# A change to a kernel

A Trainium2 kernel in raw Bass. Each change is traced through the code before it is run; then its result is given, and at the end why.

## The inputs

From the reference program:

~~~python
D_MODEL = 1024
BATCH = 1
SEQ = 256
DEPTH = 2
DEC_BATCH = 8
DEC_SEQ = 4
PAST_LEN = 1024
PAGE_SIZE = 128
HG_HEADS = 4
HG_DIM = 128
HG_WIDTH = HG_HEADS * HG_DIM
SSM_HEADS = 8
SSM_HEAD_DIM = 64
SSM_WIDTH = SSM_HEADS * SSM_HEAD_DIM
SSM_GROUPS = 2
SSM_STATE = 128
SSM_CONV = 4
SSM_CONV_DIM = SSM_WIDTH + 2 * SSM_GROUPS * SSM_STATE
ATT_WINDOWS = (128, 512, 2048)
ATT_DILATIONS = (1, 4, 16)
ATT_N_GROUPS = 3
ATT_HEADS = 4
ATT_HEAD_DIM = 64
ATT_WIDTH = ATT_HEADS * ATT_HEAD_DIM
ATT_KEYS = 128
ATT_BLOCK = 128
ATT_SCALE = ATT_HEAD_DIM ** -0.5
SCAN_CHUNK = 64
OFF_HG = 0
OFF_SSM = OFF_HG + 4 * HG_WIDTH
OFF_ATT = OFF_SSM + SSM_WIDTH + SSM_CONV_DIM + SSM_HEADS
OFF_GATE = OFF_ATT + ATT_N_GROUPS * 3 * ATT_WIDTH
N_IN = OFF_GATE + 3 * D_MODEL
D_FF = 11 * D_MODEL // 4
N_EXPERTS = 8
TOP_K = 2
D_FF_EXPERT = 7 * D_MODEL // 2
N_DENSE = (DEPTH + 1) // 2
N_MOE = DEPTH // 2
EPS = 1e-6
kernel_name = 'hybrid_hgrn2_ssd_dilated_decoder_step'
~~~

The reference program's inputs, by name, type and shape:

~~~text
x_prompt: float32 [1, 256, 1024]
x_sample: float32 [8, 4, 1024]
state_hgrn: float32 [2, 8, 4, 128, 128]
state_ssm: float32 [2, 8, 8, 64, 128]
state_conv: float32 [2, 8, 3, 1024]
cache_kv_w128: float32 [2, 8, 128, 2, 4, 64]
cache_kv_w512: float32 [2, 8, 512, 2, 4, 64]
cache_kv_w2048: float32 [2, 8, 1024, 2, 4, 64]
w_in: float32 [2, 1024, 8968]
mix_norm: float32 [2, 1024]
hgrn_lb_logits: float32 [2, 512]
hgrn_norm: float32 [2, 128]
ssm_conv_w: float32 [2, 4, 1024]
ssm_conv_b: float32 [2, 1024]
ssm_dt_bias: float32 [2, 8]
ssm_a_log: float32 [2, 8]
ssm_d: float32 [2, 8]
ssm_norm: float32 [2, 512]
att_q_norm: float32 [2, 3, 64]
att_k_norm: float32 [2, 3, 64]
w_out_hgrn: float32 [2, 512, 1024]
w_out_ssm: float32 [2, 512, 1024]
w_out_att: float32 [2, 256, 1024]
w_o: float32 [2, 1024, 1024]
ffn_norm: float32 [2, 1024]
w_ffn_up: float32 [1, 1024, 5632]
w_ffn_down: float32 [1, 2816, 1024]
w_router: float32 [1, 1024, 8]
w_moe_up: float32 [1, 8, 1024, 7168]
w_moe_down: float32 [1, 8, 3584, 1024]
~~~

## The kernel

This version passes the check below. Parts that the changes do not touch are left out, as marked.

~~~python
from contextlib import ExitStack
import concourse.bass as bass
from concourse import mybir
F32 = mybir.dt.float32
I32 = mybir.dt.int32
U32 = mybir.dt.uint32
ALU = mybir.AluOpType
ACT = mybir.ActivationFunctionType
AX = mybir.AxisListType
P = 128
D = 1024
KT = D // P
TP, DB, DS = 256, 8, 4
TS = DB * DS
T = TP + TS
DEPTH = 2
HH, SH, AH = 4, 8, 4
AG = 3
CONV = 4
TAIL = CONV - 1
NEXP = 8
FF = 11 * D // 4
FE = 7 * D // 2
EPS = 1e-6
NEG = -1e30
LN_MIN = 1e-19
SCALE = 64 ** -0.5
OFF_SSM = 4 * HH * P
OFF_DT = OFF_SSM + 512 + 1024
OFF_ATT = OFF_DT + SH
N_IN = OFF_ATT + AG * 3 * 256 + 3 * D
BLK = [(0, 128), (128, 128), (256, 32)]
LEVELS = [1, 2, 4, 8, 16, 32, 64, 128]
PADW = TAIL + TP
PADT = PADW + DB * (TAIL + DS)
CW = PADT - TAIL
SLAB = 4096
RING = 3
MRING = 7
NCH = FE // 512
NDT = FF // P
V_MIX, V_FFN, V_CW, V_CB, V_SN, V_HN, V_LB, V_QN, V_KN, V_N = 0, 8, 16, 48, 56, 60, 61, 65, 68, 71
NS_HG, NS_SSM, NS_AG, NS_OUT, NS_WO = 4, 3, 11, 3, 2
NS_MIX = NS_HG + NS_SSM + NS_AG + NS_OUT + NS_WO
NS_DUP, NS_DDN = 11, 8
NS_DENSE = NS_DUP + NS_DDN
PER = dict(
# ... lines 48 to 59 left out
def hybrid_decoder(nc, x_prompt, x_sample, state_hgrn, state_ssm, state_conv, cache_kv_w128, cache_kv_w512,
# ... lines 61 to 66 left out
    with ctx:
        def sb(name, shape, dt=F32):
            return ctx.enter_context(nc.sbuf_tensor(name, shape, dt))
        def sem(name):
            return ctx.enter_context(nc.semaphore(name))
# ... lines 72 to 75 left out
        xT = sb("xT", [P, KT, T])
        hT = sb("hT", [P, KT, T])
        arena = sb("arena", [P, 14720])
        def view(base, at, *shape):
            n = 1
            for s in shape:
                n *= s
            v = base[:, at:at + n]
            if len(shape) == 2:
                v = v.rearrange("p (a b) -> p a b", a=shape[0])
            elif len(shape) == 3:
                v = v.rearrange("p (a b c) -> p a b c", a=shape[0], b=shape[1])
            return v
# ... lines 89 to 96 left out
        G = view(arena, A0, 4, T)
# ... lines 98 to 145 left out
        yrows = view(arena, 0, 3, D)
        htok = view(arena, 0, 3, D)
        Pm = view(arena, 3072, 3, P)
        Pc = view(arena, 3456, 3, P)
        Cm = arena[:, 3840:3840 + T]
        hg = view(arena, 4128, KT, P)
        ex = [arena[:, 5152 + 512 * i:5664 + 512 * i] for i in range(2)]
        hid = [arena[:, 6176 + 512 * i:6688 + 512 * i] for i in range(2)]
        hidT = [view(arena, 7200 + 512 * i, 4, P) for i in range(2)]
        yb = arena[:, 8224:9248]
        lg = view(arena, 9248, 3, NEXP)
        top = view(arena, 9272, 3, NEXP)
        topi = view(arena, 9296, 3, NEXP).bitcast(U32)
        topf = view(arena, 9320, 3, NEXP)
        pick = view(arena, 9344, 2, NEXP)
        chosen = view(arena, 9360, 3, NEXP)
        comb = view(arena, 9384, 3, NEXP)
        rank = view(arena, 9408, 3, NEXP)
        rw = view(arena, 9432, 3, 4)
        chosenT = arena[0:NEXP, 9444:9444 + T]
        placeT = arena[0:NEXP, 9732:9732 + T]
        rcount = arena[0:1, 10020:10024]
        rounds = arena[0:1, 10024:10025].bitcast(I32)
        wr = view(arena, 10032, KT, NEXP)
        assert 12576 + 4 * T <= 14720
        sc = [view(arena, 4608 + 768 * i, 2, 384) for i in range(2)]
        PT = [view(arena, 6144 + 768 * i, 2, 384) for i in range(2)]
# ... lines 173 to 182 left out
        iota = sb("iota", [P, P])
# ... lines 184 to 196 left out
        bank = [ctx.enter_context(nc.psum_tensor(f"bank{i}", [P, 512], F32)) for i in range(8)]
        signals = {name: sem(name) for name in PER}
        raised = dict.fromkeys(PER, 0)
        def at(name, L, k=1):
            return signals[name], L * PER[name] + k
        def up(name):
            raised[name] += 1
            return signals[name], 1
# ... lines 205 to 218 left out
        def job(key, b):
            assert key not in jobs, key
            jobs[key] = (b, fills[b])
            fills[b] += 1
        acc_n = [0]
        def acc_job(key):
            job(key, 5 + acc_n[0] % 3)
            acc_n[0] += 1
        def level_banks(i):
            return (0, 1, 2) if i % 2 == 0 else (3, 4, 2)
        def level_end(L, i):
            return ("lvl", L, i, 0 if i == 7 else 2 if LEVELS[i] < DS else 1)
# ... lines 231 to 324 left out
        def plan_dense(L):
            job(("norm", L, 1), 0)
            for s in range(NS_DUP):
                for t in range(4):
                    acc_job(("up", L, s, t))
            for m in range(KT):
                acc_job(("down", L, m))
# ... lines 332 to 352 left out
        def filled(key):
            b, n = jobs[key]
            return bank_filled[b], n + 1
        def drained(key):
            b, n = jobs[key]
            return bank_drained[b], n + 1
        def psum(key):
            return bank[jobs[key][0]]
        slabs = []
        def rows_slab(w, r0, nr, c0, nc_):
            v = w[r0 * P:(r0 + nr) * P, c0:c0 + nc_].rearrange("(k p) n -> p k n", p=P)
            h = nr // 2
            return [(0, v[:, 0:h, :]), (h * nc_, v[:, h:nr, :])]
# ... lines 366 to 393 left out
        NSLAB = len(slabs)
        def slab(n, nr, w):
            return slot[n % RING][:, 0:nr * w].rearrange("p (k n) -> p k n", k=nr)
        def tail4(v):
            return v.rearrange("p (b i) -> p b i", i=DS)
        def load_rounds(eng):
            eng.wait_ge(rounds_ready, 1)
            return eng.value_load(rounds, min_val=1, max_val=-(-T // P))
        block = ctx.enter_context(nc.Block())
        LOOP = dict(m_sel=1, m_gathered=3, m_hg=2, m_weights=1, m_gu=14, m_exp=7, m_hid=7, m_turned=7, m_hidT=7,
                    m_down=7, m_y=2, m_scattered=8, m_added=8)
        loop_signals = {name: sem(name) for name in LOOP}
        loop_raised = dict.fromkeys(LOOP, 0)
        w_router_in, rounds_ready, rank_moved, dve_loop, chosen_exp, chosen_exped, chosen_ready, places_ready = map(
            sem, ("w_router_in", "rounds_ready", "rank_moved", "dve_loop", "chosen_exp", "chosen_exped",
                  "chosen_ready", "places_ready"))
        NDVE = 5 + 3 * NCH
        def lat(name, it, k):
            return loop_signals[name], (it + 1) * LOOP[name] + k
        def lup(name):
            loop_raised[name] += 1
            return loop_signals[name], 1
        def advance(eng, *names):
            for name in names:
                eng.sem_inc(loop_signals[name], LOOP[name])
# ... lines 419 to 425 left out
        PERSLOT = len(eslabs) // MRING
        def eslot(n):
            return (n + RING) % MRING
        def eslab_in(it, n):
            q = eslot(n)
            before = len(range(q, NSLAB, RING)) if q < RING else 0
            return slab_in[q], 32 * (before + it * PERSLOT + n // MRING + 1)
        def eslab_used(it, n):
            kind, c = eslabs[n]
            if kind == "d":
                return lat("m_down", it, c + 1)
            return lat("m_gu", it, 2 * c + (1 if kind == "g" else 2))
# ... lines 438 to 468 left out
        def _(pool):
            count = [0]
            def step(ins):
                count[0] += 1
                ins.then_inc(pool_order, 1)
                pool.wait_ge(pool_order, count[0])
            def say(ins, name, L, k=1):
                ins.then_inc(*up(name))
                pool.wait_ge(*at(name, L, k))
# ... lines 478 to 538 left out
            cI = hT[:, 3, 0:TS].bitcast(I32)
            gp.iota(cI, pattern=[[1, TS]], base=0, channel_multiplier=0).then_inc(consts_ready, 1)
            def store(dst, src):
                pool.dma_start(dst, src).then_inc(stored, 16)
                stores[0] += 1
            def hst_store(dst, src):
                pool.dma_start(dst, src).then_inc(st_out, 16)
            for L in range(DEPTH):
# ... lines 547 to 639 left out
                for which in range(2):
                    for b in range(DB):
# ... lines 642 to 653 left out
                        c2048 = cache_kv_w2048[L, b].rearrange("(m r) two h d -> m r two (h d)", r=16)
                        pool.dma_start(dst[:, 0, :], c128[:, which, :]).then_inc(k_in[b % 2], 16)
                        pool.dma_start(dst[:, 1:5, :], c512[:, :, which, :]).then_inc(k_in[b % 2], 16)
                        pool.dma_start(dst[0:64, 5:9, :], c2048[:, 0:4, which, :]).then_inc(k_in[b % 2], 16)
                for m in range(KT):
                    pool.wait_ge(*drained(("out", L, 2, m)))
# ... lines 660 to 671 left out
        def _(pe):
# ... lines 673 to 675 left out
            def open_bank(key):
                b, n = jobs[key]
                assert opened[b] == n, key
                opened[b] += 1
                if n > 0:
                    pe.wait_ge(bank_drained[b], n)
                return bank[b]
            def close_bank(ins, key):
                ins.then_inc(bank_filled[jobs[key][0]], 1)
            def put(out, lhsT, rhs, start=True, stop=True):
                return mm(out, lhsT, rhs, start=start, stop=stop, skip_group_check=True)
            def turn(out, in_):
                k, m = in_.shape
                if m == P:
                    return nc.tensor.transpose(out, in_, ident[0:k, 0:k])
                return put(out, in_, ident[0:k, 0:k])
            def take_slab(nr, w):
                n = n_slab[0]
                pe.wait_ge(slab_in[n % RING], 32 * (n // RING + 1))
                return slab(n, nr, w)
            def contract(key, w, c0, nk, src, width=P):
                acc = open_bank(key)
                for k in range(nk):
                    ins = put(acc[0:width, 0:T], w[:, k, c0:c0 + width], src[:, k, :], k == 0, k == nk - 1)
                return ins
            def proj_slab(L, keys, between=None, nk=KT, src=None):
                w = take_slab(nk, P * len(keys))
                for i, key in enumerate(keys):
                    ins = contract(key, w, P * i, nk, hT if src is None else src)
                    close_bank(ins, key)
                    if between is not None and i < len(keys) - 1:
                        between(i)
                n_slab[0] += 1
                if between is not None:
                    between(len(keys) - 1)
            def mean_over_features(L, which):
                acc = open_bank(("norm", L, which))
                pe.wait_ge(*at("x_squared", L, which + 1))
                for k in range(KT):
                    ins = put(acc[:, 0:T], ones[:, :], hT[:, k, :], k == 0, k == KT - 1)
                close_bank(ins, ("norm", L, which))
            def token_rows(key, src, blk, tiles):
                t0, n = BLK[blk]
                acc = open_bank(key)
                for i, m in enumerate(tiles):
                    ins = turn(acc[0:n, P * i:P * i + P], src[:, m, t0:t0 + n])
                close_bank(ins, key)
# ... lines 723 to 788 left out
            def ssd_rows(L):
# ... lines 790 to 810 left out
                for g in range(2):
                    acc = open_bank(("cb", L, g))
                    B, C = xs[:, 4 + g, :], xs[:, 6 + g, :]
# ... lines 814 to 816 left out
            def ssd_head(L, h):
                acc = open_bank(("wdecay", L, h))
                close_bank(put(acc[:, 0:T], sel[:, h, :], dts[0:SH, 2, :]), ("wdecay", L, h))
# ... lines 820 to 868 left out
            def qk_norms(L):
                for g in range(AG):
                    for k in range(4):
                        acc = open_bank(("qk_m", L, g, k))
                        if k == 0:
                            pe.wait_ge(*at("qk_sq", L, g + 1))
                        close_bank(put(acc[:, 0:T], pairs[:, :], qsq[:, k, :]), ("qk_m", L, g, k))
                for g in range(AG):
                    pe.wait_ge(*at("qk_ready", L, g + 1))
                    for b in range(3):
                        token_rows(("kvtok", L, g, b), att, b, range(6 * g + 2, 6 * g + 6))
            def scores(L, n):
                h, tb = n // 2, n % 2
                j, r = h // 2, 64 * (h % 2)
                for k in range(tb + 1):
                    acc = open_bank(("sc", L, n, k))
                    for g in range(AG):
                        ins = put(acc[:, P * g:P * g + P], att[r:r + 64, 6 * g + j, P * tb:P * tb + P],
                                  att[r:r + 64, 6 * g + 2 + j, P * k:P * k + P])
                    close_bank(ins, ("sc", L, n, k))
# ... lines 889 to 1011 left out
                    def between(i):
                        if s < 4 and i % 2 == 1:
                            level(L, 2 * s + i // 2)
                            if 2 * s + i // 2 == 0:
                                level(L, "same")
# ... lines 1017 to 1122 left out
            for k in range(6):
                pe.wait_ge(*drained(("htok", k // 2, k % 2)))
            pe.wait_ge(*drained(("place", 0)))
            pe.wait_ge(*drained(("count", 0)))
            advance(pe, "m_gathered", "m_gu", "m_turned", "m_down", "m_scattered")
            G_, U_, T_, Y_ = (bank[0], bank[1]), (bank[2], bank[3]), bank[4], (bank[5], bank[6])
            sbanks = (7, 4, 0, 1, 2, 3, 7, 4)
            nr = load_rounds(pe)
            with pe.Fori(0, nr) as r:
                with pe.Fori(0, NEXP) as e:
                    it = r * NEXP + e
                    pe.wait_ge(*lat("m_added", it, 0))
                    pe.wait_ge(*lat("m_sel", it, 1))
                    for half in range(2):
                        for i in range(4):
                            m = 4 * half + i
                            for b, (t0, n) in enumerate(BLK):
                                ins = put(bank[half][:, P * i:P * i + P], htok[0:n, b, P * m:P * m + P], Pm[0:n, b, :],
                                          b == 0, b == 2)
                        ins.then_inc(*lup("m_gathered"))
                    for b, (t0, n) in enumerate(BLK):
                        ins = turn(bank[2][:, t0:t0 + n], Pc[0:n, b, :])
                    ins.then_inc(*lup("m_gathered"))
                    for c in range(NCH + 1):
                        if c < NCH:
                            if c == 0:
                                pe.wait_ge(*lat("m_hg", it, 2))
                                pe.wait_ge(*lat("m_weights", it, 1))
                            if c >= 2:
                                pe.wait_ge(*lat("m_hid", it, c - 1))
                            for which, bb in (("g", G_), ("u", U_)):
                                n = eslabs.index((which, c))
                                pe.wait_ge(*eslab_in(it, n))
                                w = slot[eslot(n)].rearrange("p (k n) -> p k n", k=KT)
                                for k in range(KT):
                                    ins = put(bb[c % 2][:, :], hg[:, k, :], w[:, k, :], k == 0, k == KT - 1)
                                ins.then_inc(*lup("m_gu"))
                        if c > 0:
                            d = c - 1
                            pe.wait_ge(*lat("m_hid", it, d + 1))
                            if d > 0:
                                pe.wait_ge(*lat("m_hidT", it, d))
                            for i in range(4):
                                ins = turn(T_[:, P * i:P * i + P], hid[d % 2][:, P * i:P * i + P])
                            ins.then_inc(*lup("m_turned"))
                            n = eslabs.index(("d", d))
                            pe.wait_ge(*eslab_in(it, n))
                            pe.wait_ge(*lat("m_hidT", it, d + 1))
                            w = slot[eslot(n)].rearrange("p (k n) -> p k n", k=4)
                            for i in range(4):
                                for half in range(2):
                                    ins = put(Y_[half][:, :], hidT[d % 2][:, i, :], w[:, i, 512 * half:512 * half + 512],
                                              d == 0 and i == 0, d == NCH - 1 and i == 3)
                            ins.then_inc(*lup("m_down"))
                    pe.wait_ge(*lat("m_y", it, 2))
                    for m, q in enumerate(sbanks):
                        if m >= 6:
                            pe.wait_ge(*lat("m_added", it, m - 5))
                        put(bank[q][:, 0:T], yb[:, P * m:P * m + P], Cm).then_inc(*lup("m_scattered"))
            pe.wait_ge(*lat("m_added", (nr - 1) * NEXP + NEXP - 1, 8))
# ... lines 1183 to 1186 left out
        def _(act):
            count = [0]
            def step(ins):
                count[0] += 1
                ins.then_inc(act_order, 1)
                act.wait_ge(act_order, count[0])
            def say(ins, name, L, k=1):
                ins.then_inc(*up(name))
                act.wait_ge(*at(name, L, k))
            def empty(ins, key):
                ins.then_inc(bank_drained[jobs[key][0]], 1)
                act.wait_ge(*drained(key))
            def fn(out, in_, f, **kw):
                return nc.scalar.activation(out, in_, f, **kw)
            def copy_out(out, key, src):
                act.wait_ge(*filled(key))
                empty(fn(out, src, ACT.Copy), key)
            def features_mean(L, which):
                if L > 0 and which == 0:
                    act.wait_ge(*drained(("down", L - 1, KT - 1)))
# ... lines 1207 to 1216 left out
            def level_decay(L, i):
                act.wait_ge(*at("lvl_dist", L, i + 1))
                w = T if LEVELS[i] <= 16 else TP
                say(fn(dist[:, :, 0:w], dist[:, :, 0:w], ACT.Exp), "lvl_decay", L, i + 1)
# ... lines 1221 to 1266 left out
            def ssd_decays(L, h):
                act.wait_ge(*drained(("wdecay", L, h)))
                w = wb[h % 2]
                step(fn(w[:, 0:384], w[:, 0:384], ACT.Exp))
                say(fn(w[0:TS, 384:416], w[0:TS, 384:416], ACT.Exp), "w_exp", L, h + 1)
# ... lines 1272 to 1396 left out
            def dense(L):
                features_mean(L, 1)
                for s in range(NS_DUP):
                    for t in range(2):
                        key = ("up", L, s, t)
                        if s >= 2:
                            act.wait_ge(*drained(("up", L, s - 2, 2 + t)))
                        act.wait_ge(*filled(key))
                        ins = fn(ffe[s % 2][:, t, :], psum(key)[:, 0:T], ACT.Exp, scale=-1.0)
                        ins.then_inc(up_exp, 1)
                        act.wait_ge(up_exp, 2 * s + t + 1)
# ... lines 1408 to 1441 left out
            advance(act, "m_hg", "m_exp", "m_hidT", "m_y")
            nr = load_rounds(act)
            with act.Fori(0, nr) as r:
                with act.Fori(0, NEXP) as e:
                    it = r * NEXP + e
                    act.wait_ge(*lat("m_gu", it, 0))
                    for half in range(2):
                        act.wait_ge(*lat("m_gathered", it, half + 1))
                        fn(hg[:, 4 * half:4 * half + 4, :].rearrange("p a b -> p (a b)"), bank[half][:, :],
                           ACT.Copy).then_inc(*lup("m_hg"))
                    for c in range(NCH + 1):
                        if c < NCH:
                            act.wait_ge(*lat("m_hid", it, max(c - 1, 0)))
                            act.wait_ge(*lat("m_gu", it, 2 * c + 1))
                            fn(ex[c % 2], bank[c % 2][:, :], ACT.Exp, scale=-1.0).then_inc(*lup("m_exp"))
                        if c > 0:
                            d = c - 1
                            act.wait_ge(*lat("m_turned", it, d + 1))
                            act.wait_ge(*lat("m_down", it, max(d - 1, 0)))
                            fn(hidT[d % 2].rearrange("p a b -> p (a b)"), bank[4][:, :], ACT.Copy
                               ).then_inc(*lup("m_hidT"))
                    act.wait_ge(*lat("m_scattered", it, 0))
                    act.wait_ge(*lat("m_down", it, NCH))
                    for half in range(2):
                        fn(yb[:, 512 * half:512 * half + 512], bank[5 + half][:, :], ACT.Copy).then_inc(*lup("m_y"))
            for b, (t0, n) in enumerate(BLK):
                for k in range(2):
                    key = ("y", b, k)
                    copy_out(yrows[0:n, b, 512 * k:512 * k + 512], key, psum(key)[0:n, :])
        @block.vector
        def _(dve):
            count = [0]
            ve = nc.vector
            def step(ins):
                count[0] += 1
                ins.then_inc(dve_order, 1)
                dve.wait_ge(dve_order, count[0])
            def say(ins, name, L, k=1):
                ins.then_inc(*up(name))
                dve.wait_ge(*at(name, L, k))
            def empty(ins, key):
                ins.then_inc(bank_drained[jobs[key][0]], 1)
                dve.wait_ge(*drained(key))
            def tt(out, a, b, op):
                return ve.tensor_tensor(out, a, b, op)
            def sigmoid_of_exp(v):
                step(ve.tensor_scalar(v, v, 1.0, None, ALU.add))
                step(ve.reciprocal(v, v))
            def normalise(L, which):
                dve.wait_ge(*at("rstd_ready", L, which + 1))
                v = V_MIX if which == 0 else V_FFN
                for m in range(KT):
                    ins = ve.scalar_tensor_tensor(hT[:, m, :], xT[:, m, :], vecs[:, L, v + m:v + m + 1], rstd,
                                                  ALU.mult, ALU.mult)
                    if m < KT - 1:
                        step(ins)
                    else:
                        say(ins, "h_ready", L, which + 1)
# ... lines 1500 to 1593 left out
            def gate_tiles(L, s):
                a, b = max(4 * s, 18), min(4 * s + 4, 42)
                dve.wait_ge(*drained(("proj", L, 28 + b - 1)))
                for t in range(b - a):
                    dve.wait_ge(*drained(("proj", L, 28 + a + t)))
                sigmoid_of_exp(gates[:, a - 18:b - 18, :])
# ... lines 1600 to 1670 left out
            def ssd_head(L, h):
                key = ("wdecay", L, h)
                dve.wait_ge(*filled(key))
                w, a = wb[h % 2], psum(key)
                if h == 0:
                    dve.wait_ge(*drained(("tokc", L)))
                step(ve.tensor_scalar(w[:, 0:TP], a[:, 0:TP], tokc[:, 0, 0, h:h + 1], 0.0, ALU.subtract, ALU.min))
                step(ve.tensor_scalar(w[:, TP:384], a[:, P:TP], tokc[:, 1, 0, h:h + 1], 0.0, ALU.subtract, ALU.min))
                empty(ve.tensor_scalar(w[0:TS, 384:416], a[0:TS, TP:T], tokc[0:TS, 2, 0, h:h + 1], 0.0,
                                       ALU.subtract, ALU.min), key)
            def ssd_y(L, j):
                key = ("ssm_y", L, j)
                dve.wait_ge(*filled(key))
                empty(ve.scalar_tensor_tensor(yT[:, j, :], xs[:, j, :], dskip[:, L, j:j + 1], psum(key)[:, 0:T],
                                              ALU.mult, ALU.add), key)
# ... lines 1686 to 1887 left out
            for b, (t0, n) in enumerate(BLK):
# ... lines 1889 to 1899 left out
                for i in range(2):
                    step(ve.tensor_scalar(pick[0:n, i, :], iota[0:n, 0:NEXP], topf[0:n, b, i:i + 1], None, ALU.is_equal))
                step(tt(chosen[0:n, b, :], pick[0:n, 0, :], pick[0:n, 1, :], ALU.add))
                step(ve.tensor_scalar(comb[0:n, b, :], pick[0:n, 0, :], p1, None, ALU.mult))
                ins = ve.scalar_tensor_tensor(comb[0:n, b, :], pick[0:n, 1, :], p2, comb[0:n, b, :], ALU.mult, ALU.add)
# ... lines 1905 to 1919 left out
            step(ve.tensor_copy(rank[:, 0:2, :].rearrange("p b e -> p (b e)"), psum(key)[:, 0:16]))
            empty(ve.tensor_copy(rank[0:TS, 2, :], psum(key)[0:TS, 16:24]), key)
            key = ("count", 0)
            dve.wait_ge(*filled(key))
            empty(ve.tensor_reduce(rcount[:, 0:1], psum(key)[0:1, 0:NEXP], AX.X, ALU.max), key)
            step(ve.tensor_scalar(rcount[:, 1:2], rcount[:, 0:1], float(P), 1.0, ALU.is_gt, ALU.add))
            step(ve.tensor_scalar(rcount[:, 2:3], rcount[:, 0:1], 2.0 * P, None, ALU.is_gt))
            step(tt(rcount[:, 3:4], rcount[:, 1:2], rcount[:, 2:3], ALU.add))
            ins = ve.tensor_copy(rounds, rcount[:, 3:4])
            ins.then_inc(rounds_ready, 1)
            dve.wait_ge(rounds_ready, 1)
            advance(dve, "m_sel", "m_weights", "m_hid", "m_added")
            dve.sem_inc(dve_loop, NDVE)
            nr = load_rounds(dve)
            with dve.Fori(0, nr) as r:
                with dve.Fori(0, NEXP) as e:
                    it = r * NEXP + e
                    order = [0]
                    def lstep(ins):
                        order[0] += 1
                        ins.then_inc(dve_loop, 1)
                        dve.wait_ge(dve_loop, (it + 1) * NDVE + order[0])
                    dve.wait_ge(*lat("m_gathered", it, 0))
                    for b, (t0, n) in enumerate(BLK):
                        lstep(ve.tensor_scalar(Pm[0:n, b, :], iota[0:n, :], rank[0:n, b, bass.ds(e, 1)], None,
                                               ALU.is_equal))
                    for b, (t0, n) in enumerate(BLK):
                        ins = ve.tensor_scalar(Pc[0:n, b, :], Pm[0:n, b, :], comb[0:n, b, bass.ds(e, 1)], None, ALU.mult)
                        if b < 2:
                            lstep(ins)
                        else:
                            ins.then_inc(*lup("m_sel"))
                            dve.wait_ge(*lat("m_sel", it, 1))
                    dve.wait_ge(*lat("m_scattered", it, 0))
                    dve.wait_ge(*lat("m_gathered", it, 3))
                    ve.tensor_copy(Cm, bank[2][:, 0:T]).then_inc(*lup("m_weights"))
                    for c in range(NCH):
                        x = ex[c % 2]
                        dve.wait_ge(*lat("m_exp", it, c + 1))
                        lstep(ve.tensor_scalar(x, x, 1.0, None, ALU.add))
                        lstep(ve.reciprocal(x, x))
                        lstep(tt(x, x, bank[c % 2][:, :], ALU.mult))
                        dve.wait_ge(*lat("m_turned", it, max(c - 1, 0)))
                        dve.wait_ge(*lat("m_gu", it, 2 * c + 2))
                        tt(hid[c % 2], x, bank[2 + c % 2][:, :], ALU.mult).then_inc(*lup("m_hid"))
                    for m, q in enumerate((7, 4, 0, 1, 2, 3, 7, 4)):
                        dve.wait_ge(*lat("m_scattered", it, m + 1))
                        tt(xT[:, m, :], xT[:, m, :], bank[q][:, 0:T], ALU.add).then_inc(*lup("m_added"))
                    assert order[0] == NDVE, order
                dve.wait_ge(*lat("m_added", r * NEXP + NEXP - 1, 8))
                for b, (t0, n) in enumerate(BLK):
                    ve.tensor_scalar(rank[0:n, b, :], rank[0:n, b, :], float(-P), None, ALU.add
# ... lines 1972 to 1975 left out
_INS = ['x_prompt', 'x_sample', 'state_hgrn', 'state_ssm', 'state_conv', 'cache_kv_w128', 'cache_kv_w512',
# ... lines 1977 to 1979 left out
_OUTS = [(1, 256, 1024), (8, 4, 1024), (2, 1, 4, 128, 128), (2, 1, 8, 64, 128), (2, 1, 3, 1024),
# ... lines 1981 to 1983 left out
def kernel(**inputs):
# ... lines 1985 to 1990 left out
    for name in _INS:
        a = _np.ascontiguousarray(inputs[name])
        arrays[f"in_{name}_dram"] = a
        args.append(nc.dram_tensor(f"in_{name}_dram", a.shape, _mybir.dt.from_np(a.dtype), kind="ExternalInput").ap())
    for i, shape in enumerate(_OUTS):
        args.append(nc.dram_tensor(f"out_{i}_dram", shape, _mybir.dt.float32, kind="ExternalOutput").ap())
# ... lines 1997 to 2000 left out
~~~

## The check

Each version is built for the chip and then run in the instruction-level simulator with its race detector on. The run must end, and the outputs must be finite and agree with the reference within bounds. A version can fail by a data race, a semaphore race, a deadlock, NaN or inf, wrong values, a read of memory that it has not written, or a refusal by the build. The simulator fills memory that was never written with NaN and refuses most reads of bytes that still belong to an earlier tile. The race detector takes semaphore waits and drains, with what follows from them, as order. Queue order serves between TensorE's matmuls and transposes, except in the row-tile case below; on another engine it does not order a compute instruction's write after an earlier compute instruction's read, whatever the distance. It also counts as data races, when nothing orders them, two engines on one PSUM bank and 32-partition quadrant, reads included; two matmuls from different row tiles of one tiling mode into one bank and quadrant; and two Pool instructions in which different Q7 cores both read or both write the same 16 partitions, the cores being counted from each operand's start partition. A wait on an engine's compute instruction covers its earlier compute instructions. Most reads of SBUF or PSUM bytes last written under another tensor's name are refused, padding included.

## Change 1, to the kernel above

~~~diff
--- before.py
+++ after.py
@@ -37,6 +37,7 @@
 SLAB = 4096
 RING = 3
 MRING = 7
+CAP = 96
 NCH = FE // 512
 NDT = FF // P
 V_MIX, V_FFN, V_CW, V_CB, V_SN, V_HN, V_LB, V_QN, V_KN, V_N = 0, 8, 16, 48, 56, 60, 61, 65, 68, 71
@@ -145,27 +146,26 @@
         qsq = view(arena, 12576, 4, T)
         yrows = view(arena, 0, 3, D)
         htok = view(arena, 0, 3, D)
-        Pm = view(arena, 3072, 3, P)
-        Pc = view(arena, 3456, 3, P)
-        Cm = arena[:, 3840:3840 + T]
-        hg = view(arena, 4128, KT, P)
-        ex = [arena[:, 5152 + 512 * i:5664 + 512 * i] for i in range(2)]
-        hid = [arena[:, 6176 + 512 * i:6688 + 512 * i] for i in range(2)]
-        hidT = [view(arena, 7200 + 512 * i, 4, P) for i in range(2)]
-        yb = arena[:, 8224:9248]
+        Pm = view(arena, 3072, 3, CAP)
+        Pc = view(arena, 3456, 3, CAP)
+        Cm = arena[0:CAP, 3840:3840 + T]
+        hg = view(arena, 4128, KT, CAP)
+        ex = [view(arena, 5152 + 512 * i, 4, CAP) for i in range(2)]
+        hid = [view(arena, 6176 + 512 * i, 4, CAP) for i in range(2)]
+        yb = arena[0:CAP, 8224:9248]
         lg = view(arena, 9248, 3, NEXP)
         top = view(arena, 9272, 3, NEXP)
         topi = view(arena, 9296, 3, NEXP).bitcast(U32)
         topf = view(arena, 9320, 3, NEXP)
         pick = view(arena, 9344, 2, NEXP)
         chosen = view(arena, 9360, 3, NEXP)
-        comb = view(arena, 9384, 3, NEXP)
-        rank = view(arena, 9408, 3, NEXP)
-        rw = view(arena, 9432, 3, 4)
-        chosenT = arena[0:NEXP, 9444:9444 + T]
-        placeT = arena[0:NEXP, 9732:9732 + T]
-        rcount = arena[0:1, 10020:10024]
-        rounds = arena[0:1, 10024:10025].bitcast(I32)
+        comb = view(arena, 9384, 3, NEXP + 1)
+        rank = view(arena, 9412, 3, NEXP + 1)
+        rw = view(arena, 9440, 3, 4)
+        chosenT = arena[0:NEXP, 9452:9452 + T]
+        placeT = arena[0:NEXP, 9740:9740 + T]
+        rcount = arena[0:1, 10028:10032]
+        rounds = arena[0:1, 10096:10097].bitcast(I32)
         wr = view(arena, 10032, KT, NEXP)
         assert 12576 + 4 * T <= 14720
         sc = [view(arena, 4608 + 768 * i, 2, 384) for i in range(2)]
@@ -398,16 +398,17 @@
             return v.rearrange("p (b i) -> p b i", i=DS)
         def load_rounds(eng):
             eng.wait_ge(rounds_ready, 1)
-            return eng.value_load(rounds, min_val=1, max_val=-(-T // P))
+            return eng.value_load(rounds, min_val=1, max_val=-(-T // CAP))
         block = ctx.enter_context(nc.Block())
-        LOOP = dict(m_sel=1, m_gathered=3, m_hg=2, m_weights=1, m_gu=14, m_exp=7, m_hid=7, m_turned=7, m_hidT=7,
-                    m_down=7, m_y=2, m_scattered=8, m_added=8)
+        LOOP = dict(m_sel=1, m_gathered=2, m_hg=2, m_turned=1, m_weights=1, m_scattered=8, m_added=8,
+                    m_gu=14, m_exp=7, m_hid=7, m_down=7, m_y=2)
         loop_signals = {name: sem(name) for name in LOOP}
         loop_raised = dict.fromkeys(LOOP, 0)
         w_router_in, rounds_ready, rank_moved, dve_loop, chosen_exp, chosen_exped, chosen_ready, places_ready = map(
             sem, ("w_router_in", "rounds_ready", "rank_moved", "dve_loop", "chosen_exp", "chosen_exped",
                   "chosen_ready", "places_ready"))
-        NDVE = 5 + 3 * NCH
+        NSEL = 5
+        NDVE = NSEL + 3 * NCH
         def lat(name, it, k):
             return loop_signals[name], (it + 1) * LOOP[name] + k
         def lup(name):
@@ -1125,61 +1126,77 @@
             pe.wait_ge(*drained(("place", 0)))
             pe.wait_ge(*drained(("count", 0)))
             advance(pe, "m_gathered", "m_gu", "m_turned", "m_down", "m_scattered")
-            G_, U_, T_, Y_ = (bank[0], bank[1]), (bank[2], bank[3]), bank[4], (bank[5], bank[6])
-            sbanks = (7, 4, 0, 1, 2, 3, 7, 4)
+            gate_bank, up_bank, y_bank = (0, 1), (2, 3), (4, 5)
             nr = load_rounds(pe)
+            def gather(gi, after, count):
+                pe.wait_ge(*lat("m_sel", gi, 1))
+                for w in after:
+                    pe.wait_ge(*w)
+                for half in range(2):
+                    for i in range(4):
+                        m = 4 * half + i
+                        for b, (t0, n) in enumerate(BLK):
+                            ins = put(bank[6 + half][:, CAP * i:CAP * i + CAP], htok[0:n, b, P * m:P * m + P],
+                                      Pm[0:n, b, :], b == 0, b == 2)
+                    ins.then_inc(loop_signals["m_gathered"], 1)
+                    if count:
+                        loop_raised["m_gathered"] += 1
+            def scatter(gi, count):
+                pe.wait_ge(*lat("m_weights", gi, 1))
+                for m in range(KT):
+                    if m >= 2:
+                        pe.wait_ge(*lat("m_added", gi, m - 1))
+                    ins = put(bank[6 + m % 2][:, 0:T], yb[:, P * m:P * m + P], Cm)
+                    ins.then_inc(loop_signals["m_scattered"], 1)
+                    if count:
+                        loop_raised["m_scattered"] += 1
             with pe.Fori(0, nr) as r:
+                gi = r * (NEXP + 1)
+                pe.wait_ge(*lat("m_added", gi - 1, 8))
+                gather(gi, (), False)
                 with pe.Fori(0, NEXP) as e:
                     it = r * NEXP + e
-                    pe.wait_ge(*lat("m_added", it, 0))
-                    pe.wait_ge(*lat("m_sel", it, 1))
-                    for half in range(2):
-                        for i in range(4):
-                            m = 4 * half + i
-                            for b, (t0, n) in enumerate(BLK):
-                                ins = put(bank[half][:, P * i:P * i + P], htok[0:n, b, P * m:P * m + P], Pm[0:n, b, :],
-                                          b == 0, b == 2)
-                        ins.then_inc(*lup("m_gathered"))
-                    for b, (t0, n) in enumerate(BLK):
-                        ins = turn(bank[2][:, t0:t0 + n], Pc[0:n, b, :])
-                    ins.then_inc(*lup("m_gathered"))
+                    gi = r * (NEXP + 1) + e
                     for c in range(NCH + 1):
                         if c < NCH:
                             if c == 0:
-                                pe.wait_ge(*lat("m_hg", it, 2))
-                                pe.wait_ge(*lat("m_weights", it, 1))
-                            if c >= 2:
-                                pe.wait_ge(*lat("m_hid", it, c - 1))
-                            for which, bb in (("g", G_), ("u", U_)):
+                                pe.wait_ge(*lat("m_hg", gi, 2))
+                            pe.wait_ge(*lat("m_hid", it, max(c - 1, 0)))
+                            for which, bb in (("g", gate_bank), ("u", up_bank)):
                                 n = eslabs.index((which, c))
                                 pe.wait_ge(*eslab_in(it, n))
                                 w = slot[eslot(n)].rearrange("p (k n) -> p k n", k=KT)
-                                for k in range(KT):
-                                    ins = put(bb[c % 2][:, :], hg[:, k, :], w[:, k, :], k == 0, k == KT - 1)
+                                for i in range(4):
+                                    for k in range(KT):
+                                        ins = put(bank[bb[c % 2]][:, CAP * i:CAP * i + CAP],
+                                                  w[:, k, P * i:P * i + P], hg[:, k, :], k == 0, k == KT - 1)
                                 ins.then_inc(*lup("m_gu"))
-                        if c > 0:
+                        if c == 0:
+                            pe.wait_ge(*lat("m_y", it, 0))
+                            scatter(gi, True)
+                            pe.wait_ge(*lat("m_added", gi, 7))
+                            for b, (t0, n) in enumerate(BLK):
+                                ins = turn(bank[6][0:CAP, t0:t0 + n], Pc[0:n, b, :])
+                            ins.then_inc(*lup("m_turned"))
+                        else:
                             d = c - 1
-                            pe.wait_ge(*lat("m_hid", it, d + 1))
-                            if d > 0:
-                                pe.wait_ge(*lat("m_hidT", it, d))
-                            for i in range(4):
-                                ins = turn(T_[:, P * i:P * i + P], hid[d % 2][:, P * i:P * i + P])
-                            ins.then_inc(*lup("m_turned"))
+                            if c == NCH:
+                                gather(gi + 1, (lat("m_weights", gi + 1, 1), lat("m_added", gi, 8)), True)
                             n = eslabs.index(("d", d))
                             pe.wait_ge(*eslab_in(it, n))
-                            pe.wait_ge(*lat("m_hidT", it, d + 1))
+                            pe.wait_ge(*lat("m_hid", it, d + 1))
                             w = slot[eslot(n)].rearrange("p (k n) -> p k n", k=4)
                             for i in range(4):
                                 for half in range(2):
-                                    ins = put(Y_[half][:, :], hidT[d % 2][:, i, :], w[:, i, 512 * half:512 * half + 512],
-                                              d == 0 and i == 0, d == NCH - 1 and i == 3)
+                                    ins = put(bank[y_bank[half]][0:CAP, :], hid[d % 2][:, i, :],
+                                              w[:, i, 512 * half:512 * half + 512], d == 0 and i == 0,
+                                              d == NCH - 1 and i == 3)
                             ins.then_inc(*lup("m_down"))
-                    pe.wait_ge(*lat("m_y", it, 2))
-                    for m, q in enumerate(sbanks):
-                        if m >= 6:
-                            pe.wait_ge(*lat("m_added", it, m - 5))
-                        put(bank[q][:, 0:T], yb[:, P * m:P * m + P], Cm).then_inc(*lup("m_scattered"))
-            pe.wait_ge(*lat("m_added", (nr - 1) * NEXP + NEXP - 1, 8))
+                pe.wait_ge(*lat("m_y", r * NEXP + NEXP - 1, 2))
+                gi = r * (NEXP + 1) + NEXP
+                pe.wait_ge(*lat("m_hg", gi, 2))
+                scatter(gi, False)
+            pe.wait_ge(*lat("m_added", (nr - 1) * (NEXP + 1) + NEXP, 8))
             for b in range(3):
                 for k in range(2):
                     token_rows(("y", b, k), xT, b, range(4 * k, 4 * k + 4))
@@ -1439,31 +1456,31 @@
                 ins = fn(rw[0:n, b, 0:1], rw[0:n, b, 0:1], ACT.Exp)
                 ins.then_inc(chosen_exped, 1)
                 act.wait_ge(chosen_exped, b + 1)
-            advance(act, "m_hg", "m_exp", "m_hidT", "m_y")
+            advance(act, "m_hg", "m_exp", "m_y")
             nr = load_rounds(act)
             with act.Fori(0, nr) as r:
+                for half in range(2):
+                    act.wait_ge(*lat("m_gathered", r * (NEXP + 1), half + 1))
+                    fn(hg[:, 4 * half:4 * half + 4, :], bank[6 + half][:, 0:4 * CAP].rearrange("p (a b) -> p a b", a=4),
+                       ACT.Copy).then_inc(loop_signals["m_hg"], 1)
                 with act.Fori(0, NEXP) as e:
                     it = r * NEXP + e
-                    act.wait_ge(*lat("m_gu", it, 0))
+                    gi = r * (NEXP + 1) + e
+                    for c in range(NCH):
+                        act.wait_ge(*lat("m_hid", it, max(c - 1, 0)))
+                        act.wait_ge(*lat("m_gu", it, 2 * c + 1))
+                        fn(ex[c % 2], bank[c % 2][:, 0:4 * CAP].rearrange("p (a b) -> p a b", a=4), ACT.Exp,
+                           scale=-1.0).then_inc(*lup("m_exp"))
+                    act.wait_ge(*lat("m_gu", it, 2 * NCH))
                     for half in range(2):
-                        act.wait_ge(*lat("m_gathered", it, half + 1))
-                        fn(hg[:, 4 * half:4 * half + 4, :].rearrange("p a b -> p (a b)"), bank[half][:, :],
+                        act.wait_ge(*lat("m_gathered", gi + 1, half + 1))
+                        fn(hg[:, 4 * half:4 * half + 4, :],
+                           bank[6 + half][:, 0:4 * CAP].rearrange("p (a b) -> p a b", a=4),
                            ACT.Copy).then_inc(*lup("m_hg"))
-                    for c in range(NCH + 1):
-                        if c < NCH:
-                            act.wait_ge(*lat("m_hid", it, max(c - 1, 0)))
-                            act.wait_ge(*lat("m_gu", it, 2 * c + 1))
-                            fn(ex[c % 2], bank[c % 2][:, :], ACT.Exp, scale=-1.0).then_inc(*lup("m_exp"))
-                        if c > 0:
-                            d = c - 1
-                            act.wait_ge(*lat("m_turned", it, d + 1))
-                            act.wait_ge(*lat("m_down", it, max(d - 1, 0)))
-                            fn(hidT[d % 2].rearrange("p a b -> p (a b)"), bank[4][:, :], ACT.Copy
-                               ).then_inc(*lup("m_hidT"))
-                    act.wait_ge(*lat("m_scattered", it, 0))
+                    act.wait_ge(*lat("m_scattered", gi, 8))
                     act.wait_ge(*lat("m_down", it, NCH))
                     for half in range(2):
-                        fn(yb[:, 512 * half:512 * half + 512], bank[5 + half][:, :], ACT.Copy).then_inc(*lup("m_y"))
+                        fn(yb[:, 512 * half:512 * half + 512], bank[4 + half][0:CAP, :], ACT.Copy).then_inc(*lup("m_y"))
             for b, (t0, n) in enumerate(BLK):
                 for k in range(2):
                     key = ("y", b, k)
@@ -1900,8 +1917,8 @@
                 for i in range(2):
                     step(ve.tensor_scalar(pick[0:n, i, :], iota[0:n, 0:NEXP], topf[0:n, b, i:i + 1], None, ALU.is_equal))
                 step(tt(chosen[0:n, b, :], pick[0:n, 0, :], pick[0:n, 1, :], ALU.add))
-                step(ve.tensor_scalar(comb[0:n, b, :], pick[0:n, 0, :], p1, None, ALU.mult))
-                ins = ve.scalar_tensor_tensor(comb[0:n, b, :], pick[0:n, 1, :], p2, comb[0:n, b, :], ALU.mult, ALU.add)
+                step(ve.tensor_scalar(comb[0:n, b, 0:NEXP], pick[0:n, 0, :], p1, None, ALU.mult))
+                ins = ve.scalar_tensor_tensor(comb[0:n, b, 0:NEXP], pick[0:n, 1, :], p2, comb[0:n, b, 0:NEXP], ALU.mult, ALU.add)
                 if b < 2:
                     step(ins)
                 else:
@@ -1917,58 +1934,85 @@
             dve.wait_ge(places_ready, 1)
             key = ("place", 0)
             dve.wait_ge(*filled(key))
-            step(ve.tensor_copy(rank[:, 0:2, :].rearrange("p b e -> p (b e)"), psum(key)[:, 0:16]))
-            empty(ve.tensor_copy(rank[0:TS, 2, :], psum(key)[0:TS, 16:24]), key)
+            step(ve.tensor_copy(rank[:, 0:2, 0:NEXP], psum(key)[:, 0:16].rearrange("p (b e) -> p b e", b=2)))
+            empty(ve.tensor_copy(rank[0:TS, 2, 0:NEXP], psum(key)[0:TS, 16:24]), key)
+            for b, (t0, n) in enumerate(BLK):
+                step(ve.memset(rank[0:n, b, NEXP:NEXP + 1], -1.0))
+                step(ve.memset(comb[0:n, b, NEXP:NEXP + 1], 0.0))
             key = ("count", 0)
             dve.wait_ge(*filled(key))
             empty(ve.tensor_reduce(rcount[:, 0:1], psum(key)[0:1, 0:NEXP], AX.X, ALU.max), key)
-            step(ve.tensor_scalar(rcount[:, 1:2], rcount[:, 0:1], float(P), 1.0, ALU.is_gt, ALU.add))
-            step(ve.tensor_scalar(rcount[:, 2:3], rcount[:, 0:1], 2.0 * P, None, ALU.is_gt))
+            step(ve.tensor_scalar(rcount[:, 1:2], rcount[:, 0:1], float(CAP), 1.0, ALU.is_gt, ALU.add))
+            step(ve.tensor_scalar(rcount[:, 2:3], rcount[:, 0:1], 2.0 * CAP, None, ALU.is_gt))
             step(tt(rcount[:, 3:4], rcount[:, 1:2], rcount[:, 2:3], ALU.add))
             ins = ve.tensor_copy(rounds, rcount[:, 3:4])
             ins.then_inc(rounds_ready, 1)
             dve.wait_ge(rounds_ready, 1)
             advance(dve, "m_sel", "m_weights", "m_hid", "m_added")
-            dve.sem_inc(dve_loop, NDVE)
             nr = load_rounds(dve)
+            def select(gi, it, e, base, count):
+                order = [0]
+                def lstep(ins):
+                    order[0] += 1
+                    ins.then_inc(dve_loop, 1)
+                    dve.wait_ge(dve_loop, base + order[0])
+                dve.wait_ge(*lat("m_gathered", gi - 1, 2))
+                dve.wait_ge(*lat("m_turned", it, 1))
+                for b, (t0, n) in enumerate(BLK):
+                    lstep(ve.tensor_scalar(Pm[0:n, b, :], iota[0:n, 0:CAP], rank[0:n, b, bass.ds(e, 1)], None,
+                                           ALU.is_equal))
+                for b, (t0, n) in enumerate(BLK):
+                    ins = ve.tensor_scalar(Pc[0:n, b, :], Pm[0:n, b, :], comb[0:n, b, bass.ds(e, 1)], None, ALU.mult)
+                    if b < 2:
+                        lstep(ins)
+                ins.then_inc(loop_signals["m_sel"], 1)
+                if count:
+                    loop_raised["m_sel"] += 1
+            def add_scattered(gi, count):
+                for m in range(KT):
+                    dve.wait_ge(*lat("m_scattered", gi, m + 1))
+                    tt(xT[:, m, :], xT[:, m, :], bank[6 + m % 2][:, 0:T], ALU.add).then_inc(loop_signals["m_added"], 1)
+                    if count:
+                        loop_raised["m_added"] += 1
             with dve.Fori(0, nr) as r:
+                start = r * (NEXP * NDVE + NSEL + 1)
+                gi = r * (NEXP + 1)
+                select(gi, r * NEXP - 1, 0, start, False)
+                ins = ve.memset(yb, 0.0)
+                ins.then_inc(dve_loop, 1)
+                dve.wait_ge(dve_loop, start + NSEL + 1)
+                ve.memset(Cm, 0.0).then_inc(loop_signals["m_weights"], 1)
                 with dve.Fori(0, NEXP) as e:
                     it = r * NEXP + e
+                    gi = r * (NEXP + 1) + e
                     order = [0]
+                    base = r * (NEXP * NDVE + NSEL + 1) + NSEL + 1 + e * NDVE
                     def lstep(ins):
                         order[0] += 1
                         ins.then_inc(dve_loop, 1)
-                        dve.wait_ge(dve_loop, (it + 1) * NDVE + order[0])
-                    dve.wait_ge(*lat("m_gathered", it, 0))
-                    for b, (t0, n) in enumerate(BLK):
-                        lstep(ve.tensor_scalar(Pm[0:n, b, :], iota[0:n, :], rank[0:n, b, bass.ds(e, 1)], None,
-                                               ALU.is_equal))
-                    for b, (t0, n) in enumerate(BLK):
-                        ins = ve.tensor_scalar(Pc[0:n, b, :], Pm[0:n, b, :], comb[0:n, b, bass.ds(e, 1)], None, ALU.mult)
-                        if b < 2:
-                            lstep(ins)
-                        else:
-                            ins.then_inc(*lup("m_sel"))
-                            dve.wait_ge(*lat("m_sel", it, 1))
-                    dve.wait_ge(*lat("m_scattered", it, 0))
-                    dve.wait_ge(*lat("m_gathered", it, 3))
-                    ve.tensor_copy(Cm, bank[2][:, 0:T]).then_inc(*lup("m_weights"))
+                        dve.wait_ge(dve_loop, base + order[0])
+                    add_scattered(gi, True)
+                    dve.wait_ge(*lat("m_turned", it, 1))
+                    ve.tensor_copy(Cm, bank[6][0:CAP, 0:T]).then_inc(*lup("m_weights"))
                     for c in range(NCH):
+                        if c == NCH - 1:
+                            select(gi + 1, it, e + 1, base + order[0], True)
+                            order[0] += NSEL
                         x = ex[c % 2]
                         dve.wait_ge(*lat("m_exp", it, c + 1))
                         lstep(ve.tensor_scalar(x, x, 1.0, None, ALU.add))
                         lstep(ve.reciprocal(x, x))
-                        lstep(tt(x, x, bank[c % 2][:, :], ALU.mult))
-                        dve.wait_ge(*lat("m_turned", it, max(c - 1, 0)))
+                        lstep(tt(x, x, bank[c % 2][:, 0:4 * CAP].rearrange("p (a b) -> p a b", a=4), ALU.mult))
+                        dve.wait_ge(*lat("m_down", it, max(c - 1, 0)))
                         dve.wait_ge(*lat("m_gu", it, 2 * c + 2))
-                        tt(hid[c % 2], x, bank[2 + c % 2][:, :], ALU.mult).then_inc(*lup("m_hid"))
-                    for m, q in enumerate((7, 4, 0, 1, 2, 3, 7, 4)):
-                        dve.wait_ge(*lat("m_scattered", it, m + 1))
-                        tt(xT[:, m, :], xT[:, m, :], bank[q][:, 0:T], ALU.add).then_inc(*lup("m_added"))
+                        tt(hid[c % 2], x, bank[2 + c % 2][:, 0:4 * CAP].rearrange("p (a b) -> p a b", a=4), ALU.mult
+                           ).then_inc(*lup("m_hid"))
                     assert order[0] == NDVE, order
-                dve.wait_ge(*lat("m_added", r * NEXP + NEXP - 1, 8))
+                gi = r * (NEXP + 1) + NEXP
+                add_scattered(gi, False)
+                dve.wait_ge(*lat("m_added", gi, 8))
                 for b, (t0, n) in enumerate(BLK):
-                    ve.tensor_scalar(rank[0:n, b, :], rank[0:n, b, :], float(-P), None, ALU.add
+                    ve.tensor_scalar(rank[0:n, b, :], rank[0:n, b, :], float(-CAP), None, ALU.add
                                      ).then_inc(rank_moved, 1)
                 dve.wait_ge(rank_moved, r * 3 + 3)
         assert raised == {k: DEPTH * v for k, v in PER.items()}, {k: v for k, v in raised.items() if v != DEPTH * PER[k]}
~~~

### Trace

1. The hunks, in order.
- `CAP = 96` is added.
- Arena views: `Pm`, `Pc`, `hg`, `ex`, `hid` narrow to 96 columns. `Cm` and `yb` take 96 partitions, `hidT` goes, and `comb` and `rank` get 9 columns. `rw` to `rcount` shift, and `rounds` goes to 10096.
- `load_rounds` max becomes 3; `LOOP` loses `m_hidT`, and `m_gathered` becomes 2 and `m_turned` 1; `NDVE` becomes 26.
- PE: gather, scatter and the `Pc` turn share banks 6 and 7. Gate uses 0/1, up 2/3, down 4/5. The scatter is delayed by one expert, with nine scatters a round.
- ACT: the `hg` copy is prefetched, and the `hidT` copies go.
- DVE: ninth columns by memset, `select` moved ahead, zeroed `yb` and `Cm`, new `dve_loop` bases, shift by -96.

2. Does the arena layout overlap? `comb` is 9384 to 9411, `rank` 9412 to 9439, `rw` 9440 to 9452. `chosenT` ends at 9740, `placeT` at 10028, `rcount` at 10032, `wr` at 10096, and `rounds` takes 10096. `Pm` ends at 3360, `Pc` at 3744, `Cm` at 4128, `hg` at 4896. Each `ex` and `hid` needs 384 of 512. No printed MoE view overlaps. The extra `slot` entries are in lines left out, so whether one covers 10096 cannot be seen.

3. Is the mathematics the same with the operands turned? Gate: `w[:, k, P*i:P*i+P]` is stationary [128,128] and `hg[:, k, :]` moves [128,96], so the output is feature by token in 96 columns. Four blocks give 384 columns, within one bank. `start` clears the bank's bits, but each block ends before the next begins, so no partial sum is lost. `hid[d % 2][:, i, :]` is then [128 features, 96 tokens], the right stationary operand for down, giving [96,512]. The removed transpose was only needed by the old layout. `turn` with m = 96 takes the `put` path against `ident[0:n,0:n]` and gives [96,n]. Scatter contracts over 96 partitions. Shapes close.

4. Do the counts agree? `lat` is (it+1)*LOOP+k, and `advance` gives the first LOOP. All twelve names are advanced: PE five, ACT three, DVE four. Per round `m_sel`, `m_gathered`, `m_hg`, `m_weights`, `m_scattered` and `m_added` take nine groups (one outside the expert loop), matching `gi = r*9+e`. The other six take eight, matching `it`. Traced counts: `m_gathered` 2, `m_scattered` 8, `m_added` 8, `m_sel` 1, `m_gu` 14. `eslab_used` still reads `m_down` and `m_gu` by `it`.

5. `dve_loop`: the initial `sem_inc` is gone. Round 0: `start` = 0, `select` raises 5, the `yb` memset 6. Expert 0 has base 6. Chunks 0 to 5 raise 18, `select` with base+18 raises 5, the last chunk 3: 26 = `NDVE`. Expert 1 has base 32; after expert 7 the value is 214, and round 1's start is 8*26+6 = 214. Closed.

6. First trip. DVE's `select(0, -1, 0, ...)` waits `m_gathered` >= 2 and `m_turned` >= 1, both from PE's advance. It zeroes `yb`, waits, and zeroes `Cm` with `m_weights` reaching 2. PE waits `m_added` >= 8, met by the advance, gathers into banks 6 and 7, and ACT copies to `hg`. PE does gate and up 0, then `scatter(0)` waits `m_weights` >= 2. It multiplies written zeros, not NaN, so `xT` is unchanged.

7. Are banks 6 and 7 safe? Scatter m = 0 and 1 follow `m_hg(gi,2)`, so ACT's reads are over. From m = 2 each waits `m_added(gi, m-1)`, the same bank's previous reader. The turn into bank 6 waits `m_added(gi,7)`, which covers m = 6; m = 7 is in bank 7. The next gather waits `m_weights(gi+1,1)`, DVE's read of bank 6, and `m_added(gi,8)`, bank 7's last read. The final scatter waits `m_hg` for gi = 8. No pair meets.

8. Banks 0 to 5. At c, PE waits `m_hid(it, c-1)`, and chunk c-2's `m_hid` follows DVE's reads of both banks and, through `m_exp`, ACT's. At c = 0 and 1 the previous expert's seven are waited. Banks 4 and 5: `m_y(it,0)` is waited at c == 0, before the first down at c = 1. These close.

9. The removed waits. Old `m_turned` guarded `hid`; DVE now waits `m_down(it, c-1)`, which covers d = c-2, the last reader of that slot. `ex` is overwritten by ACT only after `m_hid(it, c-1)`. `hg` is rewritten after `m_gu(it,14)`. `yb` is rewritten after `m_scattered(gi,8)`. `Cm` is rewritten after all eight scatters of gi were waited in `add_scattered`.

10. `Pm` and `Pc`, since the `m_sel` self-wait is gone. The third `Pc` instruction reads `Pm` with no DVE wait after it. The next `select` waits `m_gathered(gi,2)`; PE raises that only after `m_sel(gi,1)`, so that read is ordered. `m_turned(it,1)` covers PE's read of `Pc`. The turn itself comes after `gather(gi)`, whose `m_sel` wait covers all three `Pc` writes.

11. Does the prefetch deadlock? At c = 7 PE waits `m_sel(gi+1,1)` before down 6. DVE issues that `select` before waiting for `m_exp` 7, right after hid 5. Hid 5 needs `m_down(it,4)`, down 3, issued at c = 4. Hid 6 needs `m_down(it,5)`, down 4, at c = 5. ACT's exp 6 needs `m_gu` 13 and `m_hid` 5, both before the gather. ACT then takes the gather, and `m_down` 7 follows hid 6. At c = 0 PE's scatter waits on DVE adds, and DVE is then in `add_scattered`. No cycle.

12. Last expert: `select(gi+1, it, e+1, ...)` reads column 8. `rank` there is -1, `comb` 0, both by stepped memsets on every row read; -1-96k never equals iota. The dummy `hg` is zeros and is not used by an expert.

13. Round turnover. DVE finishes `add_scattered(8)`, waits `m_added`, shifts `rank`, waits `rank_moved`. The next `yb` memset follows all scatters, which themselves followed `m_y`, so ACT's write is ordered. PE's next gather waits `m_added(gi-1,8)`. Rounds = 1 + (max>96) + (max>192), enough for 288 tokens. After the loop PE waits `m_added` of the last gi, `m_hid` 7 and `m_y` 2, so every bank is free for `y`.

14. Row tiles: K of 128, 128 and 32 in one bank all start at row 0, and K = 96 does too. The Trainium skill faults different row tiles only; these share their position. DVE's PSUM-reading `tensor_tensor` instructions each take one PSUM input, which it allows.

15. Weighing. No printed line gives a race, a cycle or a wrong index. The riskiest new access is the reuse of banks 6 and 7 by four uses; `gather(gi + 1, (lat("m_weights", gi + 1, 1), lat("m_added", gi, 8)), True)` closes it. What is left is unseen: who else holds arena 10096, and earlier users of `yb`'s bytes, now written sooner by DVE. The forecast is a pass.

Verdict before the run: it passes the check (chance of passing: 82 in 100).

### Result

The version passed the check.

## Why change 1 passed

A near version failed with a data race:

~~~text
RaceCondition: Single-core race (core 0)
READ(arena) without proper synchronization with prior op WRITE(arena) which is Activation instruction #518, but this READ is only synchronized with Activation instructions through #517.
Prior Instruction I-8782 : ACT Activation wait:S[m_down]>=R[Activation_tmp_8779] out=[dt.float32@arena_set+8224:[[14720, 96], [1, 512]]] in=[dt.float32@bank4_set:[[512, 96], [1, 512]], 0, 1, 0] func=ActivationFunctionType.Copy  update:S[m_y]++1
[cut]
~~~

From that version to this one:

~~~diff
--- before.py
+++ after.py
@@ -1173,4 +1173,5 @@
                                 ins.then_inc(*lup("m_gu"))
                         if c == 0:
+                            pe.wait_ge(*lat("m_y", it, 0))
                             scatter(gi, True)
                             pe.wait_ge(*lat("m_added", gi, 7))
@@ -1178,5 +1179,4 @@
                                 ins = turn(bank[6][0:CAP, t0:t0 + n], Pc[0:n, b, :])
                             ins.then_inc(*lup("m_turned"))
-                            pe.wait_ge(*lat("m_y", it, 0))
                         else:
                             d = c - 1
~~~

The weak point is the delayed scatter. In expert `it`, `scatter(gi, True)` multiplies `yb`, which ACT filled at the end of the previous expert. Its own waits are `lat("m_weights", gi, 1)` and `m_added`, both raised by DVE, and neither covers those copies. `lat("m_hg", gi, 2)` stops one step short: ACT makes the two `hg` copies first, then the two `yb` copies.

The message fits: the unordered write is an ACT Copy from `bank4` to `arena_set+8224`, the first half of `yb`, raising `m_y`. The read is synchronized only through #517, likely the second `hg` copy; the reader is likely the scatter matmul, though the message prints neither.

The near version had the `m_y` wait after the scatter and the turn, where it still protected banks 4 and 5 but not `yb`. Here it precedes the scatter. `lat("m_y", it, 0)` is `2*(it+1)`: two from `advance`, two per finished expert, so both halves have landed. For the last expert of a round, `lat("m_y", r * NEXP + NEXP - 1, 2)` precedes `scatter(gi, False)`. The first scatter's zeros follow `m_weights`.

The deciding rule is the check's: only semaphore waits and drains, with what follows from them, order a read on one engine after another engine's write.

On a chip. No chip run of this version is shown, and a pass in the simulator leaves that open.

The trace in hindsight. Steps 4 to 11 carried the forecast with recounted signals. The deciding read of `yb` was closed only in passing: step 8 uses `m_y(it,0)` for banks 4 and 5, step 9 treats rewriting `yb`, and step 13 merely says the scatters "themselves followed `m_y`".

Step 15 is false in "reuse of banks 6 and 7 by four uses": the code has three, gather, scatter and the `Pc` turn, and bank 7 has only two of them. Its riskiest access was also not the one the near run broke. Step 1 is wrong to say that the `load_rounds` maximum "becomes 3" and that `NDVE` "becomes 26": both already had those values. Step 13 misplaces two waits: of the three it names, PE waits only `m_added` after the loops, while `m_hid` 7 is waited in the last expert before its last down, and `m_y` 2 at the end of the round before the final scatter; its conclusion stands.

The pass settles, for this run, step 2's doubt over who else holds arena 10096 and step 15's over earlier users of the `yb` bytes; both rested on left-out lines.

To carry over. When a consumer is moved one loop trip after its producer, place the wait on the producer's own last write before the first read of that buffer, and check that the same wait is not merely guarding the producer's PSUM banks further down.
